# A change to a kernel

A Trainium2 kernel in Tile. Each change is traced through the code before it is run; then its result is given, and at the end why.

## The inputs

From the reference program:

~~~python
D_MODEL = 2048
BATCH = 1
SEQ = 512
DEPTH = 2
D_MIX = D_MODEL
CONV_W = D_MIX // 4
CONV_K = 3
SB_HEADS = 8
SB_HD = 128
SB_W = SB_HEADS * SB_HD
SB_BLOCK = 128
GLA_HEADS = 4
GLA_W = D_MIX - CONV_W - SB_W
GLA_DV = GLA_W // GLA_HEADS
GLA_DK = GLA_DV // 2
GLA_LR = 16
GLA_TAU = 16.0
GLA_CHUNK = 64
EPS = 1e-6
IN_SPLITS = (CONV_W,) * 4 + (SB_W,) * 4 + (GLA_HEADS * GLA_DK,) * 2 + (GLA_W,) * 2 + (GLA_LR,)
N_IN = sum(IN_SPLITS)
kernel_name = "hybrid_conv_stickbreak_gla_parallel"
_drawn_inputs = setup_inputs
def setup_inputs(seed: int = 0) -> dict:
    key = jax.random.key(seed)
    ks = jax.random.split(key, 12)
    f32 = jnp.float32
    n = lambda k, shape: jax.random.normal(k, shape, f32)
    x = n(ks[0], (BATCH, SEQ, D_MODEL))
    norm_g = 1.0 + 0.02 * n(ks[1], (DEPTH, D_MODEL))
    w_in = n(ks[2], (DEPTH, D_MODEL, N_IN)) * D_MODEL ** -0.5
    conv_w = n(ks[3], (DEPTH, CONV_K, CONV_W)) * CONV_K ** -0.5
    conv_b = 0.02 * n(ks[4], (DEPTH, CONV_W))
    sb_qn_g = 1.0 + 0.02 * n(ks[5], (DEPTH, SB_HD))
    sb_kn_g = 1.0 + 0.02 * n(ks[6], (DEPTH, SB_HD))
    gla_w_up = n(ks[7], (DEPTH, GLA_LR, GLA_HEADS * GLA_DK)) * GLA_LR ** -0.5
    gla_b_up = 0.02 * n(ks[8], (DEPTH, GLA_HEADS * GLA_DK))
    gla_on_g = 1.0 + 0.02 * n(ks[9], (DEPTH, GLA_DV))
    w_out = n(ks[10], (DEPTH, D_MIX, D_MODEL)) * (D_MIX ** -0.5) * 0.5
    return {"x": x, "norm_g": norm_g, "w_in": w_in, "conv_w": conv_w, "conv_b": conv_b,
            "sb_qn_g": sb_qn_g, "sb_kn_g": sb_kn_g, "gla_w_up": gla_w_up, "gla_b_up": gla_b_up,
            "gla_on_g": gla_on_g, "w_out": w_out}
def setup_inputs(seed=0):
    import zlib
    import numpy as np
    out = dict(_drawn_inputs(seed))
    spreads = {}
    factors = {'norm_g': 4.135,
     'conv_b': 26.472,
     'sb_qn_g': 35.278,
     'sb_kn_g': 35.661,
     'gla_b_up': 63.602,
     'gla_on_g': 64.0}
    for name, (base, spread) in spreads.items():
        noise = np.random.default_rng([zlib.crc32(name.encode()), seed]).standard_normal(out[name].shape)
        drawn = base * np.exp(spread * noise) if base else spread * noise
        out[name] = __import__('jax').numpy.asarray(drawn.astype(out[name].dtype))
    for name, factor in factors.items():
        out[name] = (out[name] * factor).astype(out[name].dtype)
    return out
~~~

## The kernel

This version passes the check below. Parts that the changes do not touch are left out, as marked.

~~~python
import concourse.bass as bass
import concourse.tile as tile
from concourse import bass_isa, mybir
from concourse._compat import with_exitstack
F32 = mybir.dt.float32
F16 = mybir.dt.float16
BF16 = mybir.dt.bfloat16
I32 = mybir.dt.int32
U8 = mybir.dt.uint8
AF = mybir.ActivationFunctionType
ALU = mybir.AluOpType
AX = mybir.AxisListType
LNEXP = "natural_log_exp_and_others"
PSUM = bass.MemoryType.PSUM
DRAM = bass.MemoryType.DRAM
P = 128
EPS = 1e-6
TAU = 16.0
XBITS = 7.0
RED = bass_isa.ReduceOp
MAGIC = 12582912.0
CV_H, CV_B, CV_C, CV_G = 0, 512, 1024, 1536
SB_Q, SB_K, SB_V, SB_G = 2048, 3072, 4096, 5120
GL_Q, GL_K, GL_V, GL_G, GL_LR = 6144, 6400, 6656, 7168, 7680
CHUNKS = ((((3, 0), (2, 512)), (3, 2)), (((0, 0), (1, 128)), (0, 1)))
SEVEN = {"gla": (), "conv0": (1,), "sb": (1,2,3), "conv1": (0,), "out": (2, 3, 4, 5, 6)}
@with_exitstack
def hybrid_trunk(ctx, tc, x, norm_g, w_in, conv_w, conv_b, sb_qn_g, sb_kn_g,
                 gla_w_up, gla_b_up, gla_on_g, w_out, out):
    nc = tc.nc
    V, S, G, T = nc.vector, nc.scalar, nc.gpsimd, nc.tensor
    depth, D = norm_g.shape
    seq = x.shape[1]
    KT = D // P
    NT = seq // P
    HK = KT // 2
    GW = 256
    LR = 16
    GX = GW + LR
    QK4 = HK // 2
    WT = QK4 * GX
    NG = D // GW
    const = ctx.enter_context(tc.tile_pool(name="const", bufs=1))
    stage = ctx.enter_context(tc.tile_pool(name="stage", bufs=4))
    wpool = ctx.enter_context(tc.tile_pool(name="wpool", bufs=6))
    big = ctx.enter_context(tc.tile_pool(name="big", bufs=2))
    work = ctx.enter_context(tc.tile_pool(name="work", bufs=2))
    small = ctx.enter_context(tc.tile_pool(name="small", bufs=2))
    psp = ctx.enter_context(tc.tile_pool(name="psp", bufs=3, space=PSUM))
    psz = ctx.enter_context(tc.tile_pool(name="psz", bufs=2, space=PSUM))
    psm = ctx.enter_context(tc.tile_pool(name="psm", bufs=1, space=PSUM))
    dram = ctx.enter_context(tc.tile_pool(name="dram", bufs=1, space=DRAM))
    uid = [0]
    def nm(s):
        uid[0] += 1
        return f"{s}_{uid[0]}"
    def sm(n, tag, bufs=None):
        return small.tile([P, n], F32, tag=tag, name=nm(tag), bufs=bufs)
    def wk(shape, tag, bufs=None, dt=F32):
        return work.tile(shape, dt, tag=tag, name=nm(tag), bufs=bufs)
    def newbig(tag, shape, dt):
        return big.tile(shape, dt, tag="big", name=nm(tag))
    def bank(pool, tag):
        return pool.tile([P, 512], F32, tag=tag, name=nm("ps" + tag))
    def bank2():
        return psz.tile([P, 2, 512], F32, tag="z", name=nm("psz"))
    S.preload_act_table_set(LNEXP)
    xin = x.rearrange("b s d -> (b s) d")
    xs = dram.tile([seq, D], F32, tag="xs", name="xs")
    mixd = dram.tile([KT, P, seq], F32, tag="mixd", name="mixd")
    xt = [newbig("x", [P, 2, D], F32) for _ in range(2)]
    def xload(t):
        nc.sync.dma_start(xt[t // 2][:, t % 2, :], xin[t * P:(t + 1) * P, :])
    grow = wk([4, D // 4], "e")
    nc.sync.dma_start(grow, norm_g[0].rearrange("(r c) -> r c", r=4))
    ngr = const.tile([P, depth, KT], F32, tag="ngr", name="ngr")
# ... lines 77 to 80 left out
    ones = const.tile([P, 1], F32, tag="ones", name="ones")
    V.memset(ones, 1.0)
    epst = const.tile([P, 1], F32, tag="epst", name="epst")
# ... lines 84 to 92 left out
    ident = const.tile([P, P], F32, tag="ident", name="ident")
    V.tensor_scalar(ident, colno, pno, None, ALU.is_equal)
    LEV = [64, 32, 16, 8, 4, 2, 1, 0]
    masks = const.tile([P, len(LEV), P], U8, tag="masks", name="masks")
    def make_masks():
        bits = wk([P, 2, P], "e", dt=I32)
        V.tensor_copy(bits[:, 0, :], colno)
        V.tensor_copy(bits[:, 1, :], pno.to_broadcast([P, P]))
        V.tensor_tensor(bits[:, 0, :], bits[:, 0, :], bits[:, 1, :], ALU.bitwise_xor)
        far = bits[:, 1, :].bitcast(F32)
        V.tensor_copy(far, bits[:, 0, :])
        V.tensor_scalar(bits[:, 1, :], bits[:, 1, :], 0x7F800000, None, ALU.bitwise_and)
        for li, h in enumerate(LEV):
            V.tensor_scalar(masks[:, li, :], far, float(h), None, ALU.is_equal)
    avg = const.tile([P, 1], F32, tag="avg", name="avg")
    G.memset(avg, 1.0 / P)
    HT = P // 2
    def gains(l):
        gb = [wk([P, D // 2], "g") for _ in range(2)]
        for h in range(2):
            S.dma_start(gb[h], norm_g[l, h * (D // 2):(h + 1) * (D // 2)].partition_broadcast(P))
        return gb
    NP = depth * (12 + 4 + 1 + 1 + 2 + 1)
# ... lines 116 to 130 left out
    par = const.tile([P, NP], F32, tag="par", name="par")
    def pcol(k, i):
        return par[:, base[k] + i:base[k] + i + 1]
    def allmax(src, n, tag):
        gm = sm(n, tag + "gm")
        G.partition_all_reduce(gm, src, P, RED.absmax)
        return gm
    def pow2(dst, m, lift, tag):
        c = sm(dst.shape[-1], tag + "pc")
        V.tensor_scalar(c, m, 2.0 ** -90, None, ALU.max)
        V.tensor_scalar(c.bitcast(I32), c.bitcast(I32), 0x7F800000, None, ALU.bitwise_and)
        V.tensor_scalar(dst, c, 2.0 ** lift, None, ALU.mult)
    def rsqrt(dst, src, scale, n, tag):
        r0 = sm(n, tag + "r0")
        S.activation(r0, src, AF.Ln, scale=scale, bias=epst)
        S.activation(r0, r0, AF.Exp, scale=-0.5)
        m = sm(n, tag + "rm")
        V.tensor_scalar(m, src, scale, EPS, ALU.mult, ALU.add)
        t = sm(n, tag + "rt")
        V.scalar_tensor_tensor(t, r0, -0.5, r0, ALU.mult, ALU.mult)
        V.tensor_tensor(t, t, m, ALU.mult)
        V.scalar_tensor_tensor(dst, t, 1.5, r0, ALU.add, ALU.mult)
    identb = const.tile([P, P], BF16, tag="identb", name="identb")
# ... lines 154 to 156 left out
    def gain_bits(i):
        S.activation(g3[:, i, :], grow, AF.Copy)
        if i < 2:
            V.tensor_tensor(grow, grow, g3[:, i, :], ALU.subtract)
    gps_ = [bank2(), bank2()]
    def spread(h):
        for a in range(2):
            r = 2 * h + a
            for i in range(3):
                T.matmul(gps_[h][:, a, :], identb[:4, r:r + 1].to_broadcast([4, P]), g3[:, i, :], start=i == 0,
                         stop=i == 2)
    def gain_copy(h):
        gb.append(wk([P, D // 2], "g"))
        S.activation(gb[h], gps_[h].rearrange("p a c -> p (a c)"), AF.Copy)
    xun = const.tile([P, depth], F32, tag="xun", name="xun")
    kg = const.tile([P, depth, P], F32, tag="kg", name="kg")
    zun = const.tile([P, depth], F32, tag="zun", name="zun")
    nzun = const.tile([P, depth], F32, tag="nzun", name="nzun")
    nbu = const.tile([P, depth, 2], F32, tag="nbu", name="nbu")
    onmax = const.tile([P, depth], F32, tag="onmax", name="onmax")
    gmx = sm(depth, "gmx")
    gain_bits(0)
    V.tensor_reduce(gmx, ngr, AX.X, ALU.max, apply_absolute_value=True)
# ... lines 180 to 190 left out
    xsc = const.tile([P, depth], F32, tag="xsc", name="xsc")
    xub = const.tile([P, depth], F32, tag="xub", name="xub")
    V.tensor_scalar(xub, xun.bitcast(I32), 1.0, (50 - 127 - MAGIC) * 2.0 ** 23, ALU.mult, ALU.add)
    V.tensor_scalar(xsc.bitcast(I32), xun.bitcast(I32), -1.0, float(254 << 23), ALU.mult, ALU.add)
    negi = wk([P, P], "ga", dt=F16)
    V.tensor_scalar(negi, ident, -1.0, None, ALU.mult)
    cmask = const.tile([P, P], BF16, tag="cmask", name="cmask")
    V.tensor_scalar(cmask, colno, pno, -1e30, ALU.is_ge, ALU.mult)
    def layer_consts():
# ... lines 200 to 202 left out
        for l in range(depth):
            V.tensor_reduce(onmax[:, l:l + 1], pcol("on", l), AX.X, ALU.max, apply_absolute_value=True)
            V.tensor_scalar(onmax[:, l:l + 1], onmax[:, l:l + 1], float(P) ** 0.5, None, ALU.mult)
            gq = sm(2, "kg")
            V.scalar_tensor_tensor(gq[:, 0:1], pcol("qn", l), float(P) ** -0.5, pcol("kn", l), ALU.mult, ALU.mult)
            V.tensor_scalar(gq[:, 1:2], allmax(gq[:, 0:1], 1, "k"), 2.0 ** -20, None, ALU.max)
            pow2(zun[:, l:l + 1], gq[:, 1:2], -20.0, "k")
# ... lines 210 to 217 left out
    specs = []
    modes = []
    def plan(l, src, cols, seven):
        specs.append((l, src, cols))
        modes.append(seven)
    for l in range(depth):
        for n, cols in enumerate(([(GL_V, GW)], [(GL_V + GW, GW), (GL_LR, LR)], [(GL_Q, GW)], [(GL_K, GW)],
                                  [(GL_G, GW)], [(GL_G + GW, GW)])):
            plan(l, w_in, cols, n in SEVEN["gla"])
        for j in range(2):
            if j:
                for jj in range(4):
                    for n, c0 in enumerate((SB_V, SB_G, SB_Q, SB_K)):
                        plan(l, w_in, [(c0 + jj * GW, GW)], n in SEVEN["sb"])
            for n, c0 in enumerate((CV_H, CV_C, CV_G, CV_B)):
                plan(l, w_in, [(c0 + j * GW, GW)], n in SEVEN["conv1" if j else "conv0"])
        for gi in range(NG):
            plan(l, w_out, [(gi * GW, GW)], gi in SEVEN["out"])
    ratio = {}
    loaded = {}
    cursor = [0]
    def load(i):
        with tc.high_priority():
            load_(i)
    staged, peak, scales = {}, {}, {}
    def junk(n):
        return wk([P, HK * GW], "junk", 1, dt=U8)[:, :n]
    def fetch(i):
        l, src, cols = specs[i]
        staged[i] = st = []
        for h in range(2):
            s_ = stage.tile([P, HK, GW], F32, tag="st", name=nm("st"))
            c0 = cols[0][0]
            nc.sync.dma_start(
                s_, src[l, h * HK * P:(h + 1) * HK * P, c0:c0 + GW].rearrange("(k p) n -> p k n", p=P))
            st.append(s_)
        if len(cols) > 1:
            c0, w = cols[1]
            staged[i, 2] = s_ = wk([P, KT, LR], "ga")
            nc.sync.dma_start(s_, src[l, :, c0:c0 + w].rearrange("(k p) n -> p k n", p=P))
    def wmax(i, h):
        if h == 0:
            peak[i] = sm(2 + len(specs[i][2]) // 2, "wm")
        S.activation(junk(HK * GW).rearrange("p (k n) -> p k n", k=HK), staged[i][h], AF.Square,
                     accum_out=peak[i][:, h:h + 1])
        if h and len(specs[i][2]) > 1:
            S.activation(junk(KT * LR).rearrange("p (k n) -> p k n", k=KT), staged[i, 2], AF.Square,
                         accum_out=peak[i][:, 2:3])
    def wscale(i):
        l, src, cols = specs[i]
        m = sm(1, "wq")
        if i:
            pk = peak.pop(i)
            gm = sm(pk.shape[-1], "wgm")
            G.partition_all_reduce(gm, pk, P, RED.add)
            if pk.shape[-1] > 2:
                V.tensor_tensor(gm[:, 0:1], gm[:, 0:1], gm[:, 2:3], ALU.add)
            V.tensor_scalar(m, gm[:, 0:1], gm[:, 1:2], 2.0 ** -120, ALU.add, ALU.max)
        else:
            ps = bank(psm, "m")[:, :1]
            pk = peak.pop(i)
            for j, (a, b) in enumerate(((ones, pk[:, 0:1]), (ones, pk[:, 1:2]), (pk[:, 2:3], pk[:, 2:3]))):
                T.matmul(ps, a.to_broadcast([P, P]), b, start=j == 0, stop=j == 2)
            V.tensor_scalar(m, ps, 2.0 ** -120, None, ALU.max)
# ... lines 282 to 284 left out
        u = sm(1, "wu", bufs=6)
        V.tensor_scalar(u.bitcast(I32), m, 2.0 ** 23, ratio[l] if src is w_out else xub[:, l:l + 1],
                        ALU.mult, ALU.add)
        loaded[i] = ([], u)
        scales[i] = sc
    def wtile(i):
        w = wpool.tile([P, 2, WT], F16, tag="w", name=nm("w"))
        loaded[i][0].append(w)
        return w
    def wpeak0(part):
        if part == 0:
            peak[0] = sm(3, "wm0")
        if part < 2:
            ks = slice(0, HK) if part == 0 else slice(HK // 2, HK)
            n = (ks.stop - ks.start) * GW
            S.activation(junk(n).rearrange("p (k n) -> p k n", n=GW), staged[0][part][:, ks, :GW], AF.Square,
                         accum_out=peak[0][:, part:part + 1])
        else:
            V.tensor_reduce(peak[0][:, 2:3], staged[0][1][:, :HK // 2, :GW], AX.XY, ALU.max,
                            apply_absolute_value=True)
    def quarter(i, q, hl):
        n = sum(c[1] for c in specs[i][2])
        return loaded[i][0][q][:, hl, :QK4 * n].rearrange("p (k n) -> p k n", n=n)
    def staged4(i, q):
        return staged[i][q // 2][:, (q % 2) * QK4:(q % 2 + 1) * QK4, :]
    def whi0(h, q, eng):
        wtile(0)
        hi = quarter(0, 2 * h + q, 0)
        if eng is S:
            S.activation(hi, staged4(0, 2 * h + q), AF.Copy, scale=scales[0])
        else:
            V.tensor_scalar(hi, staged4(0, 2 * h + q), scales[0], None, ALU.mult)
    his = {}
    los = {}
    def whi(i, q):
        wtile(i)
        if len(specs[i][2]) > 1:
            S.activation(quarter(i, q, 0)[:, :, GW:], staged[i, 2][:, q * QK4:(q + 1) * QK4, :], AF.Copy,
                         scale=scales[i])
        his.setdefault(i, []).append(S.activation(quarter(i, q, 0)[:, :, :GW], staged4(i, q), AF.Copy, scale=scales[i]))
    def wlo(i, q):
        hi, lo = (quarter(i, q, h) for h in range(2))
        los[i] = V.scalar_tensor_tensor(lo[:, :, :GW], staged4(i, q), scales[i], hi[:, :, :GW], ALU.mult, ALU.subtract)
        if len(specs[i][2]) > 1:
            V.scalar_tensor_tensor(lo[:, :, GW:], staged[i, 2][:, q * QK4:(q + 1) * QK4, :], scales[i], hi[:, :, GW:],
                                   ALU.mult, ALU.subtract)
# ... lines 331 to 333 left out
        def part(x):
            w = wtile(i)
            hi, lo = (w[:, h, :HK * P].rearrange("p (k n) -> p k n", n=P) for h in range(2))
            his.setdefault(i, []).append(S.activation(hi, x, AF.Copy, scale=scales[i]))
            V.scalar_tensor_tensor(lo, x, scales[i], hi, ALU.mult, ALU.subtract)
# ... lines 339 to 349 left out
    def load_(i):
        with tc.issue_after(his[i - 1][min(1, len(his[i - 1]) - 1)].ins):
            for h in range(2):
                wmax(i, h)
        wscale(i)
        if modes[i]:
            right(i)
            return
        for q in range(4):
            whi(i, q)
            wlo(i, q)
    def weights():
        i = cursor[0]
        cursor[0] += 1
        if i + 2 < len(specs):
            with tc.high_priority():
                fetch(i + 2)
        if i and i + 1 < len(specs):
            load(i + 1)
        return loaded.pop(i)
# ... lines 370 to 377 left out
    def xnorm(l, t):
        tot = ssq[:, t, 0:1]
        if l:
            tot = sm(1, "xtot")
            V.tensor_reduce(tot, ssq[:, t, :], AX.X, ALU.add)
        rstd = sm(1, "xrstd")
        rsqrt(rstd, tot, 1.0 / D, 1, "x")
        rs_ = sm(1, "xrs")
        V.tensor_tensor(rs_, rstd, xsc[:, l:l + 1], ALU.mult)
        xscale[t] = rs_
    def xgain(t, h):
        xv = xt[t // 2][:, t % 2, h * (D // 2):(h + 1) * (D // 2)]
        V.scalar_tensor_tensor(xv, xv, xscale[t], gb[h], ALU.mult, ALU.mult)
    xps = {}
    def xhigh(t, h, dst):
        xv = xt[t // 2][:, t % 2, :]
        xps[t, h] = ps = bank2().rearrange("p a (k c) -> p (a k) c", c=P)
        for i in range(HK):
            k = h * HK + i
            T.matmul(ps[:, i, :], xv[:, k * P:(k + 1) * P], ident, start=i % 4 == 0, stop=True, is_transpose=True,
                     skip_group_check=True)
        S.activation(dst[0][:, h * HK:(h + 1) * HK, t, :], ps, AF.Copy)
    def xlow(t, h, dst, on_pe):
        ps = xps.pop((t, h))
        xh, xl = (a[:, h * HK:(h + 1) * HK, t, :] for a in dst)
        if not on_pe:
            V.tensor_tensor(xl, ps, xh, ALU.subtract)
            return
        for i in range(0, HK, 4):
            T.matmul(ps[:, i:i + 4, :], negi, xh[:, i:i + 4, :], start=False, stop=True, skip_group_check=True)
        S.activation(xl, ps, AF.Copy)
# ... lines 409 to 422 left out
    mix = [const.tile([P, KT, NT, P], F16, tag=f"act{i}", name=f"act{i}") for i in range(2)]
    def xsquare(t):
        S.activation(junk(D), xt[t // 2][:, t % 2, :], AF.Square, accum_out=ssq[:, t, 0:1])
# ... lines 426 to 483 left out
    def wview(w, hl, k, n):
        return w[k // QK4][:, hl, (k % QK4) * n:(k % QK4 + 1) * n]
    def project_cols():
        w, u = weights()
        ps = [bank(psp, "p") for _ in range(2)]
# ... lines 489 to 502 left out
        ps = [bank(psp, "p") for _ in range(2)]
# ... lines 504 to 514 left out
    def project_by_token(n):
        w, u = weights()
        for t in range(NT):
            o = bank(psp, "p")
            for i, (a_, part) in enumerate(((xh, 0), (xl, 0), (xh, 1))):
                for k in range(KT):
                    T.matmul(o[:, :n], a_[:, k, t, :], wview(w, part, k, n),
                             start=i == 0 and k == 0, stop=i == 2 and k == KT - 1)
            yield t, o, u
    def quarters(sums):
        def own(th, kh):
            return [a[:, kh * HK:(kh + 1) * HK, 2 * th:2 * th + 2, :] for a in mix]
        return own(0, 0), sums[1], own(0, 1), sums[0], sums[2], sums[3], own(1, 1)
# ... lines 528 to 543 left out
        def tmp(tag):
            return wk([P, 2 * P], tag, 1)
# ... lines 546 to 572 left out
        def __init__(self, dst):
            self.dst = dst
        def add(self, o, ps, s):
            V.tensor_tensor(o, ps, s, ALU.add)
        def sub(self, o, ps, s):
            V.tensor_tensor(o, ps, s, ALU.subtract)
        def first(self, ps):
            with tc.high_priority():
                S.activation(self.dst(0, 0), self.like(ps), AF.Copy)
        def last4(self, vv, ps):
            with tc.high_priority():
                V.tensor_tensor(self.dst(1, 1), self.like(vv), self.like(ps), ALU.subtract)
        def plus(self, r, c, ps, s):
            with tc.high_priority():
                V.tensor_tensor(self.dst(r, c), self.like(ps), self.like(s), ALU.add)
        def like(self, a):
            return a
    def cols7(sums, dst):
        def at(r, c):
            return dst[:, c, r * 2 * P:(r + 1) * 2 * P]
        return seven(quarters(sums), True, lambda u: Raw(at))
    class RawToks(Raw):
        def like(self, a):
            return a.rearrange("p (t c) -> p t c", c=P)
    def toks7(sums, dst):
        def at(r, c):
            return dst[:, 2 * r:2 * r + 2, c * P:(c + 1) * P]
        return seven(quarters(sums), False, lambda u: RawToks(at))
    def column_sums(pieces):
        tt = V.tensor_tensor
        for x11, x12, x21, x22 in pieces:
            tt(x22, x21, x22, ALU.subtract)
            tt(x21, x11, x21, ALU.subtract)
            tt(x11, x22, x11, ALU.subtract)
            tt(x12, x12, x11, ALU.add)
# ... lines 608 to 629 left out
    for l in range(depth):
        last = l == depth - 1
        m32 = None
        def cols(dst):
            if modes[cursor[0]]:
                u = cols7(sums, dst)
                return [dst[:, c, :] for c in range(2)], u
            return project_cols()
        def toks(tag, bufs):
            if modes[cursor[0]]:
                raw = wk([P, NT, GW], tag, bufs)
                u = toks7(sums, raw)
                return [raw[:, 2 * b:2 * b + 2, :].rearrange("p t c -> p (t c)") for b in range(2)], u, raw
            return *project_toks(), None
        def gate(mx=None):
            g = wk([P, 2, seq], "g")
            ps, u = cols(g)
            for c in range(2):
                if ps[c].tensor is not g.tensor:
                    with tc.high_priority():
                        S.activation(g[:, c, :], ps[c], AF.Copy)
            ps = [g[:, c, :] for c in range(2)]
            nu = sm(1, "nu")
            S.activation(nu, u, AF.Copy, scale=-1.0)
            for c in range(2):
                a = wk([P, seq], "ga")
                S.activation(a, ps[c], AF.Exp, scale=nu)
                V.tensor_scalar(a, a, 2.0 ** 62, None, ALU.min)
                S.activation(a, a, AF.Ln, bias=1.0)
                S.activation(a, a, AF.Exp, scale=-1.0)
                V.scalar_tensor_tensor(g[:, c, :], ps[c], u, a, ALU.mult, ALU.mult)
            if mx is not None:
                V.tensor_reduce(mx, g, AX.XY, ALU.max, apply_absolute_value=True)
            return g
        pmix = sm(8, "pmix")
        def mixscale(j, m, tag):
            pow2(pmix[:, j:j + 1], m, -12.0, tag)
        def spill(k, y):
            nc.sync.dma_start(mixd[k], y)
        gv = [wk([P, 2, NT, GW], "v", dt=F16) for _ in range(2)]
        gu = sm(2, "gu")
        def split_v(v, t, o):
            S.activation(v[:, 0, t, :], o, AF.Copy, scale=2.0 ** -14)
            V.scalar_tensor_tensor(v[:, 1, t, :], o, 2.0 ** -14, v[:, 0, t, :], ALU.mult, ALU.subtract)
# ... lines 674 to 744 left out
        gg = []
# ... lines 746 to 751 left out
        def split_src(e, dst, b):
            hi, lo = (dst(a) for a in src16[b])
            S.activation(hi, e, AF.Copy)
            V.tensor_tensor(lo, e, hi, ALU.subtract)
        def split_tgt(e, b):
            for hh in range(2):
                hs = slice(hh * HT, (hh + 1) * HT)
                eh = e[hs].rearrange("p (g c) -> p g c", c=HT)
                hi, lo = (a[hs, :, hh, :] for a in tgt16[b])
                S.activation(hi, eh, AF.Copy)
                V.tensor_tensor(lo, eh, hi, ALU.subtract)
        def mm3(o, sb, ss, tb, g0, g1):
            for i, (a, b) in enumerate(((0, 0), (0, 1), (1, 0))):
                T.matmul(o, src16[sb][a][:, ss], tgt16[tb][b][:, g0:g1].rearrange("p g h c -> p (g h c)"),
                         start=i == 0, stop=i == 2)
        tsl = [slice(t * P, (t + 1) * P) for t in range(NT)]
        for p in range(2):
# ... lines 769 to 774 left out
                def sides(a):
                    a4 = a.rearrange("p (b s j) -> p b s j", s=2, j=h)
                    return a4[:, :, 0, :], a4[:, :, 1, :]
# ... lines 778 to 811 left out
            for two, bias in ((0, (nT[:, p, 0:1], None, nT[:, p, 2:3], None)),
# ... lines 813 to 815 left out
                for t in range(NT):
                    tgt = int(t >= 2 if two else t % 2)
                    et = e[:, tgt, n[tgt] * P:(n[tgt] + 1) * P]
                    n[tgt] += 1
                    S.activation(et, Pp[:, tsl[t]], AF.Exp, scale=(-1.0 if tgt else 1.0) / TAU,
                                 bias=bias[t] if bias[t] is not None else 0.0)
                    V.scalar_tensor_tensor(et, et, 1.0, (q_ if tgt else k_)[:, tsl[t]], ALU.min, ALU.mult)
                split_src(e[:, 0, :], lambda a: a[:, :256], two)
                split_tgt(e[:, 1, :], two)
            for i in range(NT):
                S.activation(att16[0][:, i], attd[:, i], AF.Copy, scale=2.0 ** -21)
                V.scalar_tensor_tensor(att16[1][:, i], attd[:, i], 2.0 ** -21, att16[0][:, i], ALU.mult, ALU.subtract)
            ax = [wk([P, 2, 512], tag, dt=F16) for tag in ("za", "za", "e")]
            aps = bank2()
            mm3(aps[:, 0, :256], 0, tsl[0], 0, 0, 2)
# ... lines 831 to 834 left out
            for a, o in zip(ax, (aps[:, 0], aps[:, 1], aps2[:, 0])):
                S.activation(a[:, 0], o, AF.Copy, scale=2.0 ** -21)
                V.scalar_tensor_tensor(a[:, 1], o, 2.0 ** -21, a[:, 0], ALU.mult, ALU.subtract)
            ops2 = bank2()
            for hh in range(2):
                ops_ = ops2[:, hh, :]
                seqmm = [(tsl[t], t, [a[:, t, hh, :] for a in att16]) for t in range(NT)]
                for t, cs, a, g0, g1 in ((0, tsl[1], ax[0], 0, 2), (2, tsl[3], ax[0], 2, 4),
                                         (0, slice(256, 512), ax[1], 0, 4), (1, slice(256, 512), ax[2], 0, 4)):
                    seqmm.append((cs, t, [a[:, i].rearrange("p (g h c) -> p g h c", h=2, c=HT)[:, g0:g1, hh, :]
                                          for i in range(2)]))
                for i, (cs, t, a) in enumerate(seqmm):
                    for n, (vi, ai) in enumerate(((0, 0), (0, 1), (1, 0))):
                        T.matmul(ops_[:, cs], gv[p][:, vi, t, hh * P:(hh + 1) * P], a[ai], start=i == n == 0,
                                 stop=i == len(seqmm) - 1 and n == 2, skip_group_check=True)
            for hh in range(2):
                ops_ = ops2[:, hh, :]
                o_ = wk([P, seq], "za")
                V.tensor_scalar(o_, ops_, gu[:, p:p + 1], None, ALU.mult)
                sq = wk([P, seq], "e")
                S.activation(sq, o_, AF.Square)
                ms = bank(psm, "m")
                T.matmul(ms, avg.to_broadcast([P, P]), sq, start=True, stop=True)
                r_ = wk([P, seq], "e")
                S.activation(r_, ms, AF.Ln, bias=epst)
                S.activation(r_, r_, AF.Exp, scale=-0.5)
                V.tensor_tensor(sq, r_, r_, ALU.mult)
                V.scalar_tensor_tensor(sq, ms, EPS, sq, ALU.add, ALU.mult)
                V.tensor_scalar(sq, sq, -0.5, 1.5, ALU.mult, ALU.add)
                V.tensor_tensor(r_, r_, sq, ALU.mult)
                V.tensor_tensor(o_, o_, r_, ALU.mult)
                V.scalar_tensor_tensor(o_, o_, pcol("on", l), gg[p][:, hh, :], ALU.mult, ALU.mult)
                spill(12 + 2 * p + hh, o_)
        def mix_unit():
            pmx = allmax(pmix, 8, "r")
            V.tensor_reduce(pmx[:, 0:1], pmx, AX.X, ALU.max)
            ratio[l] = sm(1, "rub")
            V.tensor_scalar(ratio[l], pmx[:, 0:1].bitcast(I32), 1.0, (50 - 127 - MAGIC) * 2.0 ** 23, ALU.mult, ALU.add)
            rp = sm(1, "rpm")
            V.reciprocal(rp, pmx[:, 0:1])
            return rp
        def mix_load():
            m = [newbig("m", [P, HK, seq], F32) for _ in range(2)]
            for k0 in (0, 4, 8, 12):
                for k in range(k0, k0 + 4):
                    if k not in (2, 3, 10, 11):
                        nc.sync.dma_start(m[k // HK][:, k % HK, :], mixd[k])
            return m
        def mix_split(k, s_):
            y = m32[k // HK][:, k % HK:k % HK + 2, :]
            hi, lo = (a[:, k:k + 2].rearrange("p k t c -> p k (t c)") for a in mix)
            S.activation(hi, y, AF.Copy, scale=s_)
            V.scalar_tensor_tensor(lo, y, s_, hi, ALU.mult, ALU.subtract)
        def mix_sums(s_):
            h = seq // 2
            views = [[m32[kh][:, :, th * h:(th + 1) * h] for kh in range(2)] for th in range(2)]
            for k in (0, HK // 2):
                column_sums([[views[th][kh][:, k:k + HK // 2, :] for th, kh in ((0, 0), (0, 1), (1, 0), (1, 1))]])
            tags = iter((("g", 2), ("g", 2), ("zw", 1), ("raw", 2), ("raw", 2), ("v", 2), ("v", 2), ("qp", 1)))
            sums = {}
            for i, (th, kh) in ((1, (0, 0)), (0, (1, 1)), (2, (1, 0)), (3, (0, 1))):
                sums[i] = hi, lo = [wk([P, HK, 2, P], *next(tags), F16) for _ in range(2)]
                for k in (0, HK // 2):
                    ks = slice(k, k + HK // 2)
                    y = views[th][kh][:, ks, :]
                    a, b = (x[:, ks].rearrange("p k t c -> p k (t c)") for x in (hi, lo))
                    S.activation(a, y, AF.Copy, scale=s_)
                    V.scalar_tensor_tensor(b, y, s_, a, ALU.mult, ALU.subtract)
            return sums
        def conv_in(j, then=lambda: None):
            hb = wk([P, 2, seq], "qT")
            made = modes[cursor[0]]
            ph, uh = cols(hb)
            if not made:
                for c in range(2):
                    S.activation(hb[:, c, :], ph[c], AF.Copy)
            then()
            y = wk([P, 2, seq], "kT")
            ps, u = cols(y)
            uu = sm(1, "uu")
            V.tensor_tensor(uu, uh, u, ALU.mult)
            for c in range(2):
                V.scalar_tensor_tensor(hb[:, c, :], ps[c], uu, hb[:, c, :], ALU.mult, ALU.mult)
            for c in range(2):
                ch = 2 * j + c
                def w_(i):
                    return pcol("cw", (l * 3 + i) * 4 + ch)
                V.tensor_scalar(y[:, c, :], hb[:, c, :], w_(2), pcol("cb", l * 4 + ch), ALU.mult, ALU.add)
                for d in (1, 2):
                    V.scalar_tensor_tensor(y[:, c, d:], hb[:, c, :seq - d], w_(2 - d), y[:, c, d:], ALU.mult, ALU.add)
            then()
            return y
        def conv_out(j, y, then=lambda: None):
            g = gate()
            V.tensor_tensor(y, y, g, ALU.mult)
            bound = sm(2, "cm")
            def limit(m):
                V.tensor_reduce(m, y, AX.XY, ALU.max, apply_absolute_value=True)
                return m
            then()
            s_ = None
            if j:
                V.tensor_scalar(bound[:, 1:2], limit(bound[:, 0:1]), loaded[cursor[0]][1], 2.0 ** 28, ALU.mult, ALU.mult)
                mixscale(j, bound[:, 1:2], "c")
                s_ = mix_unit()
            ps, u = cols(None if j else wk([P, 2, seq], "qT"))
            for c in range(2):
                V.scalar_tensor_tensor(m32[0][:, 2 + c, :] if j else y[:, c, :], ps[c], u, y[:, c, :], ALU.mult, ALU.mult)
            if not j:
                mixscale(j, limit(bound[:, 0:1]), "c")
                for c in range(2):
                    spill(2 * j + c, y[:, c, :])
            return s_
        conv_out(0, conv_in(0))
        later = []
        held = []
        def go():
            if later:
                later.pop(0)()
        def attend(j, qT, kT, vh, vl, vu, g):
            th = [None, None]
            def scores(hh):
                th[hh] = wk([P, 2, 10, P], "th", 2, F16)
                for n, (qtiles, _) in enumerate(CHUNKS):
                    zw = sum((t + 1) * P for t, _ in qtiles)
                    z = bank2().rearrange("p a c -> p (a c)")
                    for t, o in qtiles:
                        for i, (a_, b_) in enumerate(((0, 0), (0, 1), (1, 0))):
                            T.matmul(z[:, o:o + (t + 1) * P], qT[:, a_, t, hh, :], kT[:, b_, :t + 1, hh, :],
                                     start=i == 0 and o % 512 == 0, stop=False, skip_group_check=True)
                        T.matmul(z[:, o + t * P:o + (t + 1) * P], identb, cmask, start=False, stop=True,
                                 skip_group_check=True)
                    a = wk([P, 896], "za")
                    parts = a.bitcast(F16)
                    a = a[:, :zw]
                    zs = zun[:, l:l + 1]
                    S.activation(a, z[:, :zw], AF.Abs, scale=zs)
                    S.activation(a, a, AF.Exp, scale=-1.0)
                    S.activation(a, a, AF.Ln, bias=1.0)
                    w = wk([P, zw], "zw", 1)
                    S.activation(w, z[:, :zw], AF.Relu, scale=zs)
                    for t, o in qtiles:
                        grow_, keep_ = (x[:, o:o + (t + 1) * P][:, ::-1] for x in (w, a))
                        V.tensor_tensor_scan(keep_, grow_, keep_, 0.0, ALU.add, ALU.add)
                    V.scalar_tensor_tensor(w, z[:, :zw], zs, a, ALU.mult, ALU.subtract)
                    S.activation(w, w, AF.Exp)
                    wh, wl = parts[:, :zw], parts[:, 896:896 + zw]
                    S.activation(wh, w, AF.Copy, scale=2.0 ** 14)
                    V.scalar_tensor_tensor(wl, w, 2.0 ** 14, wh, ALU.mult, ALU.subtract)
                    for i, part in enumerate((wh, wl)):
                        nc.sync.dma_start_transpose(th[hh][:, i, 7 * n:7 * n + zw // P, :], part)
            def values(hh):
                hs = slice(hh * P, (hh + 1) * P)
                op = bank(psm, "m").rearrange("p (t c) -> p t c", c=P)
                k = 4 + 2 * j + hh
                y = wk([P, NT, P], "e") if m32 is None else \
                    m32[k // HK][:, k % HK, :].rearrange("p (t c) -> p t c", c=P)
                for n, (qtiles, cols) in enumerate(CHUNKS):
                    at = {t: 7 * n + o // P for t, o in qtiles}
                    top, q0 = max(at), min(at)
                    for kt in range(top + 1):
                        ts_ = [t for t in cols if t >= kt]
                        first = at[ts_[0]] + kt
                        step = at[cols[1]] - at[cols[0]]
                        c0 = 2 * n + cols.index(ts_[0])
                        for i, (a_, b_) in enumerate(((vh, 0), (vh, 1), (vl, 0))):
                            T.matmul(op[:, c0:c0 + len(ts_), :], a_[:, kt, hs],
                                     th[hh][:, b_, first:first + (len(ts_) - 1) * step + 1:step, :],
                                     start=n == i == kt == 0, stop=n == 1 and i == 2 and kt == top,
                                     skip_group_check=True)
                for n, (_, cols) in enumerate(CHUNKS):
                    q0 = min(cols)
                    a = op[:, 2 * n:2 * n + 2, :]
                    V.scalar_tensor_tensor(y[:, q0:q0 + 2, :], a[:, ::-1, :] if cols[0] > cols[1] else a, vu,
                                           g[:, hh, q0 * P:(q0 + 2) * P].rearrange("p (t c) -> p t c", c=P),
                                           ALU.mult, ALU.mult)
                if m32 is None:
                    spill(k, y.rearrange("p t c -> p (t c)"))
            prior = held.pop() if held else lambda: None
            if j < 3:
                held.append(lambda: values(1))
                later.extend((lambda: scores(0), prior, lambda: scores(1), lambda: values(0)))
            else:
                later.extend((lambda: scores(0), lambda: (prior(), scores(1)), lambda: values(0), lambda: values(1)))
        for j in range(4):
            bm = sm(2, "bm")
            ps, u, _ = toks("raw", 2)
            vhl = wk([P, 2, NT, GW], "v", dt=F16)
            vh, vl = vhl[:, 0], vhl[:, 1]
            for b in range(2):
                bs = slice(2 * b, 2 * b + 2)
                v3 = ps[b].rearrange("p (a c) -> p a c", a=2)
                S.activation(vh[:, bs, :], v3, AF.Copy, scale=2.0 ** -14)
                V.scalar_tensor_tensor(vl[:, bs, :], v3, 2.0 ** -14, vh[:, bs, :], ALU.mult, ALU.subtract)
            vu = sm(1, "vu")
            S.activation(vu, u, AF.Copy)
            go()
            g = gate(bm[:, 1:2])
            m = sm(1, "sbm")
            V.tensor_scalar(m, bm[:, 1:2], vu, 2.0 ** 28, ALU.mult, ALU.mult)
            mixscale(2 + j, m, "b")
            go()
            qkT = []
            for gain in (None, kg[:, l, :]):
                ps, u, raw = toks("raw", 2)
                sq = sm(8, "qs")
                made = raw is not None
                raw = raw if made else wk([P, NT, GW], "raw")
                for b in range(2):
                    rb = raw[:, 2 * b:2 * b + 2, :]
                    if not made:
                        S.activation(rb, ps[b].rearrange("p (a c) -> p a c", a=2), AF.Copy)
                    e = wk([P, 2 * GW], "e")
                    S.activation(e, rb.rearrange("p a c -> p (a c)"), AF.Square)
                    V.tensor_reduce(sq[:, 4 * b:4 * b + 4], e.rearrange("p (a c) -> p a c", c=P), AX.X, ALU.add)
                u2 = sm(1, "qu2")
                V.tensor_scalar(u2, u, u, 1.0 / P, ALU.mult, ALU.mult)
                rs = sm(8, "qr")
                rsqrt(rs, sq, u2, 8, "q")
                V.tensor_scalar(rs, rs, u, None, ALU.mult)
                if gain is None:
                    r8 = raw.rearrange("p a (h c) -> p (a h) c", c=P)
                    V.tensor_tensor(r8, r8, rs.rearrange("p (a o) -> p a o", o=1).to_broadcast([P, 8, P]), ALU.mult)
                else:
                    for t in range(NT):
                        for hh in range(2):
                            rp = raw[:, t, hh * P:(hh + 1) * P]
                            V.scalar_tensor_tensor(rp, rp, rs[:, 2 * t + hh:2 * t + hh + 1], gain, ALU.mult, ALU.mult)
                top = 2.0 ** 10 if gain is None else 1.0
                parts = wk([P, 2, NT * GW], "qp", 1, F16)
                S.activation(parts[:, 0], raw.rearrange("p t c -> p (t c)"), AF.Copy, scale=top)
                V.scalar_tensor_tensor(parts[:, 1], raw.rearrange("p t c -> p (t c)"), top, parts[:, 0],
                                       ALU.mult, ALU.subtract)
                nT_ = wk([P, 2, NT, 2, P], "kT" if qkT else "qT", dt=F16)
                for i in range(2):
                    nc.sync.dma_start_transpose(nT_[:, i].rearrange("p t h c -> p (t h) c"), parts[:, i])
                qkT.append(nT_)
                go()
            attend(j, *qkT, vh, vl, vu, g)
        y = conv_in(1, go)
        m32 = mix_load()
        s_ = conv_out(1, y, go)
        while later:
            go()
        LATE = (10, 11, 2, 3)
        for k in (0, 4, 6, 8, 12, 14, 10, 2):
            mix_split(k, s_)
        if any(modes[cursor[0]:cursor[0] + NG]):
            sums = mix_sums(s_)
        if not last:
            xt = [newbig("x", [P, 2, D], F32) for _ in range(2)]
            ssq = sm(NT * NG, "ssq").rearrange("p (t g) -> p t g", g=NG)
            gb = gains(l + 1)
        res_src = xin if l == 0 else xs
        def land(gi, dst, t, n, c0, w, ot):
            to = out[0] if last else xs
            nc.sync.dma_start(to[t * P:(t + n) * P, c0:c0 + w].rearrange("(t p) c -> p t c", p=P), dst)
            if not last:
                if ot is not None:
                    nc.sync.dma_start(xt[t // 2][:, t % 2:t % 2 + n, c0:c0 + w], dst)
        def square(gi, t, dst):
            S.activation(junk(GW), dst, AF.Square, accum_out=ssq[:, t, gi:gi + 1])
        def place(gi, t, n, c0, w, ot):
            if ot is not None:
                o = c0 - gi * GW
                return ot[:, t:t + n, o:o + w]
            return xt[t // 2][:, t % 2:t % 2 + n, c0:c0 + w]
        def finish(gi, t, n, ps, u, rt, ot):
            dst = place(gi, t, n, gi * GW, GW, ot)
            V.scalar_tensor_tensor(dst, ps.rearrange("p (a c) -> p a c", c=GW)[:, :n, :], u, rt[:, t:t + n, :],
                                   ALU.mult, ALU.add)
            land(gi, dst, t, n, gi * GW, GW, ot)
            if not last:
                for i in range(n):
                    square(gi, t + i, dst[:, i, :])
        class Residual:
            def __init__(self, gi, u, rt, ot):
                self.gi, self.unit, self.rt, self.ot = gi, u, rt, ot
            def at(self, r, c):
                return (place(self.gi, 2 * r, 2, self.gi * GW + c * P, P, self.ot),
                        self.rt[:, 2 * r:2 * r + 2, c * P:(c + 1) * P])
            def like(self, a):
                return a.rearrange("p (t c) -> p t c", c=P)
            def add(self, o, ps, s):
                V.scalar_tensor_tensor(o, ps, self.unit, s, ALU.mult, ALU.add)
            def sub(self, o, ps, s):
                V.scalar_tensor_tensor(o, ps, self.unit, s, ALU.mult, ALU.subtract)
            def first(self, ps):
                dst, r = self.at(0, 0)
                with tc.high_priority():
                    V.scalar_tensor_tensor(dst, self.like(ps), self.unit, r, ALU.mult, ALU.add)
            def last4(self, vv, ps):
                self.nu = sm(1, "nu")
                S.activation(self.nu, self.unit, AF.Copy, scale=-1.0)
                dst, r = self.at(1, 1)
                V.tensor_tensor(r, self.like(vv), r, ALU.add)
                with tc.high_priority():
                    V.scalar_tensor_tensor(dst, self.like(ps), self.nu, r, ALU.mult, ALU.add)
            def plus(self, r_, c, ps, s):
                dst, r = self.at(r_, c)
                V.tensor_tensor(r, self.like(s), r, ALU.add)
                with tc.high_priority():
                    V.scalar_tensor_tensor(dst, self.like(ps), self.unit, r, ALU.mult, ALU.add)
        for gi in range(NG):
            rt = wk([P, NT, GW], "qT")
            S.dma_start(rt, res_src[:, gi * GW:(gi + 1) * GW].rearrange("(t p) c -> p t c", p=P))
            ot = wk([P, NT, GW], "kT") if last or gi < 2 else None
            if modes[cursor[0]]:
                seven(quarters(sums), False, lambda u: Residual(gi, u, rt, ot))
# ... lines 1144 to 1159 left out
_INS = ["x", "norm_g", "w_in", "conv_w", "conv_b", "sb_qn_g", "sb_kn_g",
        "gla_w_up", "gla_b_up", "gla_on_g", "w_out"]
_OUTS = [((1, 512, 2048), "float32")]
def kernel(**inputs):
# ... lines 1164 to 1170 left out
    for name in _INS:
        a = _np.ascontiguousarray(inputs[name])
        arrays[f"in_{name}_dram"] = a
        args.append(nc.dram_tensor(f"in_{name}_dram", a.shape, _mybir.dt.from_np(a.dtype), kind="ExternalInput").ap())
    for i, (shape, dtype) in enumerate(_OUTS):
        dt = _mybir.dt.from_np(_np.dtype(dtype))
        args.append(nc.dram_tensor(f"out_{i}_dram", shape, dt, kind="ExternalOutput").ap())
# ... lines 1178 to 1183 left out
~~~

## The check

Each version is built for the chip and then run in the instruction-level simulator with its race detector on. The run must end, and the outputs must be finite and agree with the reference within bounds. A version can fail by a data race, a semaphore race, a deadlock, NaN or inf, wrong values, a read of memory that it has not written, or a refusal by the build. The simulator fills memory that was never written with NaN and refuses most reads of bytes that still belong to an earlier tile. Tile gives a tile its slot at its first write; tiles of one tag take their slots in the order in which the code first writes them, while other ready work may be reordered; a deadlock over slots is found when the kernel is built.

## Change 1, to the kernel above

~~~diff
--- before.py
+++ after.py
@@ -227,7 +227,7 @@
         for j in range(2):
             if j:
                 for jj in range(4):
-                    for n, c0 in enumerate((SB_V, SB_G, SB_Q, SB_K)):
+                    for n, c0 in ((2, SB_Q), (3, SB_K), (0, SB_V), (1, SB_G)):
                         plan(l, w_in, [(c0 + jj * GW, GW)], n in SEVEN["sb"])
             for n, c0 in enumerate((CV_H, CV_C, CV_G, CV_B)):
                 plan(l, w_in, [(c0 + j * GW, GW)], n in SEVEN["conv1" if j else "conv0"])
@@ -858,12 +858,11 @@
                 r_ = wk([P, seq], "e")
                 S.activation(r_, ms, AF.Ln, bias=epst)
                 S.activation(r_, r_, AF.Exp, scale=-0.5)
-                V.tensor_tensor(sq, r_, r_, ALU.mult)
-                V.scalar_tensor_tensor(sq, ms, EPS, sq, ALU.add, ALU.mult)
-                V.tensor_scalar(sq, sq, -0.5, 1.5, ALU.mult, ALU.add)
-                V.tensor_tensor(r_, r_, sq, ALU.mult)
-                V.tensor_tensor(o_, o_, r_, ALU.mult)
-                V.scalar_tensor_tensor(o_, o_, pcol("on", l), gg[p][:, hh, :], ALU.mult, ALU.mult)
+                V.scalar_tensor_tensor(sq, ms, EPS, r_, ALU.add, ALU.mult)
+                V.tensor_tensor(sq, sq, r_, ALU.mult)
+                V.scalar_tensor_tensor(r_, sq, 3.0, r_, ALU.subtract, ALU.mult)
+                V.scalar_tensor_tensor(r_, r_, -0.5, o_, ALU.mult, ALU.mult)
+                V.scalar_tensor_tensor(o_, r_, pcol("on", l), gg[p][:, hh, :], ALU.mult, ALU.mult)
                 spill(12 + 2 * p + hh, o_)
         def mix_unit():
             pmx = allmax(pmix, 8, "r")
@@ -901,7 +900,7 @@
                     S.activation(a, y, AF.Copy, scale=s_)
                     V.scalar_tensor_tensor(b, y, s_, a, ALU.mult, ALU.subtract)
             return sums
-        def conv_in(j, then=lambda: None):
+        def conv_in(j, then=lambda: None, last_=lambda: None):
             hb = wk([P, 2, seq], "qT")
             made = modes[cursor[0]]
             ph, uh = cols(hb)
@@ -922,7 +921,7 @@
                 V.tensor_scalar(y[:, c, :], hb[:, c, :], w_(2), pcol("cb", l * 4 + ch), ALU.mult, ALU.add)
                 for d in (1, 2):
                     V.scalar_tensor_tensor(y[:, c, d:], hb[:, c, :seq - d], w_(2 - d), y[:, c, d:], ALU.mult, ALU.add)
-            then()
+            last_()
             return y
         def conv_out(j, y, then=lambda: None):
             g = gate()
@@ -947,7 +946,6 @@
             return s_
         conv_out(0, conv_in(0))
         later = []
-        held = []
         def go():
             if later:
                 later.pop(0)()
@@ -1010,30 +1008,9 @@
                                            ALU.mult, ALU.mult)
                 if m32 is None:
                     spill(k, y.rearrange("p t c -> p (t c)"))
-            prior = held.pop() if held else lambda: None
-            if j < 3:
-                held.append(lambda: values(1))
-                later.extend((lambda: scores(0), prior, lambda: scores(1), lambda: values(0)))
-            else:
-                later.extend((lambda: scores(0), lambda: (prior(), scores(1)), lambda: values(0), lambda: values(1)))
+            later.extend((lambda: scores(0), lambda: scores(1), lambda: values(0), lambda: values(1)))
         for j in range(4):
             bm = sm(2, "bm")
-            ps, u, _ = toks("raw", 2)
-            vhl = wk([P, 2, NT, GW], "v", dt=F16)
-            vh, vl = vhl[:, 0], vhl[:, 1]
-            for b in range(2):
-                bs = slice(2 * b, 2 * b + 2)
-                v3 = ps[b].rearrange("p (a c) -> p a c", a=2)
-                S.activation(vh[:, bs, :], v3, AF.Copy, scale=2.0 ** -14)
-                V.scalar_tensor_tensor(vl[:, bs, :], v3, 2.0 ** -14, vh[:, bs, :], ALU.mult, ALU.subtract)
-            vu = sm(1, "vu")
-            S.activation(vu, u, AF.Copy)
-            go()
-            g = gate(bm[:, 1:2])
-            m = sm(1, "sbm")
-            V.tensor_scalar(m, bm[:, 1:2], vu, 2.0 ** 28, ALU.mult, ALU.mult)
-            mixscale(2 + j, m, "b")
-            go()
             qkT = []
             for gain in (None, kg[:, l, :]):
                 ps, u, raw = toks("raw", 2)
@@ -1070,9 +1047,28 @@
                     nc.sync.dma_start_transpose(nT_[:, i].rearrange("p t h c -> p (t h) c"), parts[:, i])
                 qkT.append(nT_)
                 go()
+            ps, u, _ = toks("raw", 2)
+            vhl = wk([P, 2, NT, GW], "v", dt=F16)
+            vh, vl = vhl[:, 0], vhl[:, 1]
+            for b in range(2):
+                bs = slice(2 * b, 2 * b + 2)
+                v3 = ps[b].rearrange("p (a c) -> p a c", a=2)
+                S.activation(vh[:, bs, :], v3, AF.Copy, scale=2.0 ** -14)
+                V.scalar_tensor_tensor(vl[:, bs, :], v3, 2.0 ** -14, vh[:, bs, :], ALU.mult, ALU.subtract)
+            vu = sm(1, "vu")
+            S.activation(vu, u, AF.Copy)
+            go()
+            g = gate(bm[:, 1:2])
+            m = sm(1, "sbm")
+            V.tensor_scalar(m, bm[:, 1:2], vu, 2.0 ** 28, ALU.mult, ALU.mult)
+            mixscale(2 + j, m, "b")
             attend(j, *qkT, vh, vl, vu, g)
-        y = conv_in(1, go)
-        m32 = mix_load()
+            go()
+        def load_mix():
+            nonlocal m32
+            m32 = mix_load()
+            go()
+        y = conv_in(1, go, load_mix)
         s_ = conv_out(1, y, go)
         while later:
             go()
~~~

### Trace

1. The hunks, in order.
 - `plan` order for the SB group: columns now come Q, K, V, G, with `n` still 2, 3, 0, 1.
 - GLA norm tail: six VectorE ops become five over `sq`, `r_`, `o_` (tags "e", "za") and bank `ms`.
 - `conv_in` gains `last_`, and its closing `then()` becomes `last_()`.
 - `held` is removed.
 - `attend` queues scores(0), scores(1), values(0), values(1) for every j.
 - The V and gate blocks move after the Q/K loop. One `go()` follows `attend`, and the one after `mixscale(2 + j, ...)` is gone.
 - `load_mix` sets `m32` inside `conv_in(1)`, then calls `go()`.

2. Weight order. Does each consumer get its own columns and mode? `weights()` takes `cursor[0]` in sequence. The body of j now calls `toks` for Q, `toks` for K, `toks` for V, then `gate` for G, so the specs match. `SEVEN["sb"]` is (1,2,3), so G, Q and K keep mode true and V keeps false, because `n` stays tied to the column. The mode sequence per j is T T F T, after conv0's last F and before conv1's H, which is T. `load(i+1)` reads `his[i]`, which both `whi` and the printed `part` fill, so a key exists in either mode. The body of `right` is partly left out, and so is any reader of `los`; neither can be judged.

3. PSUM held across a `go()`. V in mode false returns banks from `project_toks`. Both `vh` and `vl` splits read them before the following `go()`, and `vu` copies `u`. Q and K are made into `raw` and transposed before their `go()`. Thus no projection bank is pending when scores or values ask for "z" or "m".

4. GLA algebra. With r the first estimate and m = ms + EPS: `sq` = m·r; `sq` = m·r²; `r_` = (m·r² − 3)·r; `r_` = −0.5·r_·o = o·r·(1.5 − 0.5·m·r²); `o_` = that × gain × gate. The old code gave r·(1.5 − 0.5·m·r²)·o, the same value. Is any value overwritten before its last use? The first new op overwrites `sq`, whose last reader is the matmul into `ms`, and that op reads `ms`, so it follows the matmul. The third op overwrites `r_` in place element by element, and no later line needs the old r. `o_` is read by the fourth op and written by the fifth. Only `ms` is in PSUM in its op, which satisfies the single-PSUM-input limit for VectorE that the Trainium skill states on its PSUM page. The same-engine read-after-write chain is ordered by Tile's tracked dependencies.

5. The queue, run by hand. At j=0, `later` is empty through Q, K and V; `attend(0)` adds four and `go()` runs s0(0). At j=1: after Q, s1(0); after K, v0(0); after V, v1(0); gate; attend; s0(1). j=2 and j=3 repeat this. After j=3's closing `go()` there remain s1(3), v0(3), v1(3). `conv_in(1)` runs s1(3) at `then()`; `load_mix` runs v0(3) after the assignment; `conv_out` runs v1(3). The queue is empty before the `while later`, and nothing is dropped along with `held`.

6. Slots, at the default of 2 unless stated.
 - "qT": Q(1) is written while Q(0) awaits s1(0), so two live. Q(2) comes after s1(0). At the end `hb` joins Q(3), again two.
 - "kT": K(1) is written after s1(0). `y` of conv1 comes after s1(3).
 - "v": vhl(1) coexists with vhl(0) until v1(0); vhl(2) comes after v1(0) in code.
 - "vu": the same pattern, two.
 - "g": gate(1) comes after v1(0). conv1's gate coexists with g(3), since v1(3) follows it: two.
 - "th": s0(1) and s1(1) come after v0(0) and v1(0).
 - "qp", one slot: K's parts follow the transposes of Q's parts, and no score step uses that tag.
 
 Could one tag demand a slot whose release sits behind it? In each row the third tile is written after the last reader of the first, so no cycle appears. Besides its "th" tile, the s1(0) step between Q(1) and K(1) needs "za", "zw" and "z", all released within a score step.

7. `high_priority` writes. Could `seven` fill gate(j+1)'s g early and block? Its slot is that of g(j−1), whose last reader is v1(j−1), code of the previous trip. The order of first writes within the tag remains.

8. `m32`. `nonlocal m32` finds the variable in `hybrid_trunk`, set by `m32 = None` at the head of each layer. `values` and `mix_split` read the same cell. v0(3) runs after assignment, so k = 10 goes to `m32[1][:, 2, :]`, and v1(3) writes k = 11. Does anything meet `None` too late or too early? v1(2), k = 9, runs after V of j=3, while `m32` is `None`, so it spills.

9. `mix_load` coverage. It loads k 0, 1, 4 to 9 and 12 to 15. Writers: conv0 spills 0 and 1; heads 0 to 2 spill 4 to 9; GLA spills 12 to 15. All of these stand earlier in code than `load_mix`, so the loads depend on written DRAM. Rows 2, 3, 10 and 11 are written directly: 2 and 3 by `conv_out(1)`, 10 and 11 by values. `mix_split` runs after all of them. The "big" slots are requested after conv1's H and C products, as they were when `mix_load` followed `conv_in(1)`, so the earlier tenants' readers already precede them.

10. Scales. `pmix` columns 2 to 5 come from `mixscale(2 + j, ...)`, still once per j and still after `vu` and `bm[:, 1:2]`. `mix_unit` runs in `conv_out(1)`, after all of them. `kg` and `zun` are set in `layer_consts`, partly left out; the printed SB loop does not call it, so moving blocks within that loop cannot place Q or K ahead of it.

11. Weighing. No fault was found. The riskiest new access is v0(3) writing its head into `m32` from inside `conv_in(1)`; `m32 = mix_load()` directly ahead of `go()` in `load_mix` closes it. Next comes vhl(j+1) living beside vhl(j), closed by the `go()` after V that retires values(1) of j. What remains is the unseen part of `right` and `seven`, with the new mode order T T F T. The forecast is a pass.

Verdict before the run: it passes the check (chance of passing: 88 in 100).

### Result

The version passed the check.

## Why change 1 passed

A near version read memory that it had not written, or went out of bounds:

~~~text
RuntimeError: Attempt to read data for sbuf tensor m_935_9167 (id: 819) accessed memory that's potentially conflicting with
  - s_138_999 (line 62, id: 138)
~~~

From that version to this one:

~~~diff
--- before.py
+++ after.py
@@ -901,5 +901,5 @@
                     V.scalar_tensor_tensor(b, y, s_, a, ALU.mult, ALU.subtract)
             return sums
-        def conv_in(j, then=lambda: None):
+        def conv_in(j, then=lambda: None, last_=lambda: None):
             hb = wk([P, 2, seq], "qT")
             made = modes[cursor[0]]
@@ -922,5 +922,5 @@
                 for d in (1, 2):
                     V.scalar_tensor_tensor(y[:, c, d:], hb[:, c, :seq - d], w_(2 - d), y[:, c, d:], ALU.mult, ALU.add)
-            then()
+            last_()
             return y
         def conv_out(j, y, then=lambda: None):
@@ -1065,6 +1065,9 @@
             attend(j, *qkT, vh, vl, vu, g)
             go()
-        y = conv_in(1, go)
-        m32 = mix_load()
+        def load_mix():
+            nonlocal m32
+            m32 = mix_load()
+            go()
+        y = conv_in(1, go, load_mix)
         s_ = conv_out(1, y, go)
         while later:
~~~

The weak place is the late head rows of `m32`. `mix_load` skips k = 2, 3, 10 and 11, so `values` and `conv_out(1)` must write those rows in place, and `mix_split(10, s_)` reads 10 and 11.

After j = 3's closing `go()`, three entries remain: scores(1), values(0), values(1). In this version `then()` in `conv_in(1)` runs scores(1). `last_()` then runs `load_mix`, which sets `m32` before its `go()` runs values(0), with k = 4 + 6 + 0 = 10. `values` therefore writes `m32[1][:, 2, :]`. `conv_out`'s `then()` runs values(1), row 11.

The near version ended `conv_in` with `then()`, ahead of `m32 = mix_load()`. There values(0) met `m32 is None` and spilled to `mixd[10]`, which `mix_load` never loads, so that row of the new "m" tile stayed unwritten. The message names a read of `m_935_9167` over bytes of `s_138_999`. Likely this is row 10, read in `mix_split` or `mix_sums`, in a slot that an earlier tile had held; the message names neither row nor reader.

The deciding rule, that every row be written before it is read, comes from the code and the simulator's message.

The trace in hindsight. Steps 5, 8 and 9 together decided it: the queue count puts values(0) of j = 3 in `load_mix`, after the assignment, and the skipped rows show why that matters.

One slip, in step 9: "heads 0 to 2 spill 4 to 9". Those are the trips j = 0 to 2, two heads each, so six heads for six rows; the conclusion stands.

Step 2 left `right` and the readers of `los` open, and step 10 left `layer_consts` open. The pass settles in the simulator that the new weight order T T F T and the slot order build and run; nothing on a chip was run.

To carry over. When deferred closures choose their destination from a variable set later, count the queue entries call by call and check that each closure whose row the bulk load skips runs after that assignment.
